# A change to a kernel

A Trainium2 kernel in Tile for eight cores. Each change is traced through the code before it is run; then its result is given, and at the end why.

## The inputs

From the reference program:

~~~python
D_MODEL = 2048
BATCH = 1
SEQ = 512
DEPTH = 1
POOL_WINDOWS = (2, 4, 8, 16)
POOL_GROUPS = 4
POOL_GROUP_DIM = D_MODEL // 16
POOL_WIDTH = POOL_GROUPS * POOL_GROUP_DIM
GDN_HEAD_DIM = 128
GDN_HEADS = (3 * D_MODEL // 8) // GDN_HEAD_DIM
GDN_WIDTH = GDN_HEADS * GDN_HEAD_DIM
GDN_CONV = 4
GDN_CHUNK = 64
LRU_BLOCK_DIM = 128
LRU_WIDTH = D_MODEL - POOL_WIDTH - GDN_WIDTH
LRU_BLOCKS = LRU_WIDTH // LRU_BLOCK_DIM
LRU_CONV = 4
LRU_C = 8.0
IN_SIZES = (POOL_WIDTH, GDN_WIDTH, GDN_WIDTH, GDN_WIDTH, GDN_WIDTH, GDN_HEADS, GDN_HEADS, LRU_WIDTH, LRU_WIDTH)
IN_COLS = POOL_WIDTH + 4 * GDN_WIDTH + 2 * GDN_HEADS + 2 * LRU_WIDTH
D_FF = 3 * D_MODEL
FFN_CONV = 3
EPS = 1e-6
kernel_name = 'hymba_pool_gdn_rglru_convffn'
~~~

The reference program's inputs, by name, type and shape, before any split over the cores:

~~~text
x: bfloat16 [1, 512, 2048]
norm1_w: bfloat16 [1, 2048]
w_in: bfloat16 [1, 2048, 5132]
pool_w: bfloat16 [1, 4, 128, 128]
pool_b: bfloat16 [1, 4, 128]
pool_scale: bfloat16 [1, 512]
gdn_conv_w: bfloat16 [1, 4, 2304]
gdn_a_log: bfloat16 [1, 6]
gdn_dt_bias: bfloat16 [1, 6]
gdn_norm_w: bfloat16 [1, 128]
lru_conv_w: bfloat16 [1, 4, 768]
lru_conv_b: bfloat16 [1, 768]
lru_wa: bfloat16 [1, 6, 128, 128]
lru_ba: bfloat16 [1, 768]
lru_wx: bfloat16 [1, 6, 128, 128]
lru_bx: bfloat16 [1, 768]
lru_lambda: bfloat16 [1, 768]
w_out: bfloat16 [1, 2048, 2048]
norm2_w: bfloat16 [1, 2048]
ffn_up: bfloat16 [1, 2048, 12288]
ffn_conv_w: bfloat16 [1, 3, 6144]
ffn_down: bfloat16 [1, 6144, 2048]
final_norm_w: bfloat16 [2048]
~~~

## The kernel

This version passes the check below. Parts that the changes do not touch are left out, as marked.

~~~python
import numpy as np
import ml_dtypes
from concourse import mybir
import concourse.bass as bass
from concourse.mybir import AluOpType as A, ActivationFunctionType as F
BF = mybir.dt.bfloat16
F32 = mybir.dt.float32
GROUPS = [list(range(8))]
ALL8 = ("core_a", "core_b", "hbm")
LEVELS = (1, 2, 4, 8, 16, 32, 64)
EPS = 1e-6
def input_shard_spec():
    return {
        "x": (None, ALL8, None),
        "w_out": (None, None, ALL8),
        "ffn_down": (None, ALL8, None),
        "ffn_conv_w": (None, None, ALL8),
    }
def const_tables():
    p = np.arange(128)[:, None]
    q = np.arange(128)[None, :]
    ident = (p == q)
    cb1 = np.stack([ident, p <= q], 1).astype(ml_dtypes.bfloat16)
    masks = []
    for b in LEVELS:
        masks.append(((p // b) % 2 == 0) & (q // b == p // b + 1))
    for b in LEVELS[:-1]:
        masks.append(((q // b) % 2 == 0) & (p // b == q // b + 1))
    cb2 = np.stack(masks, 1).astype(ml_dtypes.bfloat16)
    sel = np.zeros((128, 4, 64))
    for j in range(4):
        for k in range(128):
            sel[k, j, 4 * (k % 16) + j] = 1
    m16 = np.zeros((128, 64), np.float32)
    for a in range(64):
        for b in range(64):
            if a // 4 == b // 4:
                m16[a, b] = 1
    m8 = (p // 8 == q // 8).astype(np.float32)
    absel = np.zeros((12, 6, 2), np.float32)
    for h in range(6):
        absel[h, h, 0] = 1
        absel[6 + h, h, 1] = 1
    band = np.zeros((8, 128, 3, 256))
    for c in range(8):
        w, base, t0 = (2, 4, 8, 16)[c % 4], 192 * (c // 4), 256 * (c // 4)
        for t in range(t0, t0 + 256):
            for s in range(max(0, t - w + 1), t + 1):
                band[c, (s - base) % 128, (s - base) // 128, t - t0] += 1.0 / min(t + 1, w)
            band[c, (t - base) % 128, (t - base) // 128, t - t0] -= 1
    return dict(cb1=cb1, cb2=cb2, sel=sel.astype(ml_dtypes.bfloat16), m16=m16, m8=m8, absel=absel,
                band=band.astype(ml_dtypes.bfloat16))
def kernel(tc, ins, outs):
    nc = tc.nc
    out = outs[0][0]
    V, S, G, T = nc.vector, nc.scalar, nc.gpsimd, nc.tensor
    dma = nc.sync.dma_start
    tabs = {k: nc.inline_tensor(v, name="tab_" + k) for k, v in const_tables().items()}
    pid = nc.sync.partition_id()
    h6 = pid % 6
    p4 = pid % 4
    vpid = nc.vector.partition_id()
    vhalf = vpid // 4
    win = ins["w_in"][0].rearrange("(k p) f -> p k f", p=128)
    up = ins["ffn_up"][0].rearrange("(k p) f -> p k f", p=128)
    with (
        tc.sbuf_pool(name="keep", bufs=1) as keep,
        tc.psum_pool(name="ps", bufs=1) as pp,
        tc.manual_schedule(engines={mybir.EngineType.Activation, mybir.EngineType.SP, mybir.EngineType.PE, mybir.EngineType.DVE, mybir.EngineType.Pool}),
    ):
        cnt = [0]
        def bank(i, dtype=F32, shape=None):
            cnt[0] += 1
            if shape is None:
                shape = [128, 512] if dtype == F32 else [128, 1024]
            return pp.tile(shape, dtype, name="bk%d_%d" % (i, cnt[0]), tag="bank%d" % i)
        rot = [0]
        def mm(dtype=F32, shape=None, at=None):
            rot[0] = (rot[0] + 1) % 4 if at is None else at
            return bank(rot[0], dtype, shape)
        fixed = {"k": 1, "xr": 2, "q": 1, "v": 3, "gr": 2, "z": 2}
        cfixed = {"k": 3, "xr": 0, "q": 1, "v": 3}
        kt = lambda shape, dtype, name: keep.tile(shape, dtype, name=name, tag=name)
        cb1 = kt([128, 2, 128], BF, "cb1")
        ident, trib = cb1[:, 0, :], cb1[:, 1, :]
        ones = kt([128, 128], BF, "ones")[:]
        onesf = kt([128, 128], F32, "onesf")[:]
        sel = kt([128, 4, 64], BF, "sel")
        m16 = kt([64, 64], F32, "m16")
        absel = kt([12, 2], F32, "absel")
        eps_t = kt([128, 5], F32, "eps_t")
        prmA = kt([16, 128], BF, "prmA")
        prmB = kt([25, 128], BF, "prmB")
        n1r = kt([16, 128], BF, "n1r")
        n1 = kt([128, 16], F32, "n1")
        PA = kt([128, 16], F32, "PA")
        PT = kt([128, 25], F32, "PT")
        y2_all = kt([128, 16, 512], BF, "y2_all")
        yl_all = y2_all[:, 0:8]
        yp_all = y2_all[:, 8:12].rearrange("p a f -> p (a f)").rearrange("p (r t) -> p r t", r=8)
        n2r = kt([2, 128], BF, "n2r")
        yg_all = kt([128, 2, 8, 256], BF, "yg_all")
        x1_all = [kt([128, 2, 8, 256], BF, "x1_all0"), kt([128, 8, 512], BF, "x1_all1")]
        ss_all = kt([8, 512], F32, "ss_all")
        xr64 = kt([64, 8, 256], BF, "xr64")
        xo = kt([64, 8, 256], BF, "xo")
        wout = kt([128, 16, 256], BF, "wout")
        upw = [[kt([128, 16, 256], BF, "upw%d_%d" % (gv, i)) if i < 1 else None for i in range(3)] for gv in range(2)]
        x1T = kt([128, 2, 512], BF, "x1T")
        early_cm = tc.sbuf_pool(name="early", bufs=1, reuse_waits="tile")
        early = early_cm.__enter__()
        shared = {"xt": "P0", "dua": "P0", "la": "P0", "ssr": "P0", "dla": "P1",
                  "m2": "P1", "sq": "P2", "tr": "P2", "nth": "P3", "wab": "P3",
                  "lnm": "P4", "lno": "P4", "lnt_k": "P4", "bi": "P5", "x1q": "P5", "yp": "tq",
                  "w_k": "W0", "w_gr": "W0", "w_xr": "W1", "w_z": "W1", "w_q": "W2", "w_pool": "W2",
                  "uT": "rk_k", "u": "sqt_k", "dT": "tv", "kkb": "dg2", "osq": "LB8", "th": "s_k", "tz": "skb", "tk": "kbT", "hh": "ti",
                  "qd": "raw_k", "sqt_q": "hTm0", "yg0": "UB32", "pob": "LB16", "yl": "LB32", "egI": "hTm1", "ro": "UB2", "gz": "UB4", "ogt": "UB8", "x1s0": "LB1", "x1s1": "LB2", "ggr": "UB16", "mh": "LB4"}
        et = lambda shape, dtype, name: early.tile(shape, dtype, name=name, tag=shared.get(name, name))
        xt = et([128, 1024], BF, "xt")
        wab = et([128, 16, 12], BF, "wab")
        wb = {n: et([128, 16, 128], BF, "w_" + n) for n in ("q", "k", "v", "xr")}
        cb2 = et([128, 13, 128], BF, "cb2")
        band = et([128, 3, 256], BF, "band")
        poolw = et([128, 128], BF, "poolw")
        wawx = et([128, 2, 128], BF, "wawx")
        alog = et([128, 2], BF, "alog")
        hTm = [et([128, 4, 2, 64], BF, "hTm%d" % i) for i in range(2)]
        hT = [et([128, 8, 8, 64], BF, "hT%d" % i) for i in range(2)]
        ab_all = et([12, 8, 64], F32, "ab_all")
        rs = et([128, 8, 64], F32, "rs")
        xin = ins["x"][0]
        for h in range(2):
            dma(out=xt[64 * h:64 * h + 64, :], in_=xin[:, 1024 * h:1024 * h + 1024])
        S.dma_start(out=cb1[:], in_=tabs["cb1"][:, :, :])
        S.dma_start(out=n1r[:], in_=ins["norm1_w"][0].rearrange("(k p) -> k p", p=128))
        S.preload_act_table_set("natural_log_exp_and_others")
        c0 = 128 * h6
        dma(out=wab[:], in_=win[:, :, 3584:3596])
        dma(out=wb["k"][:], in_=win[:, :, bass.ds(1280 + 128 * h6, 128)])
        dma(out=prmA[0:12, :], in_=ins["gdn_conv_w"][0].rearrange("t (j h c) -> t j h c", j=3, c=128)[:, :, bass.ds(h6, 1), :].rearrange("t j a c -> (t j a) c"))
        dma(out=prmA[12:16, :], in_=ins["lru_conv_w"][0][:, bass.ds(c0, 128)])
        dma(out=absel[:], in_=tabs["absel"][:, bass.ds(h6, 1), :].rearrange("p a b -> p (a b)"))
        dma(out=alog[:, 0:1], in_=ins["gdn_a_log"][0:1, bass.ds(h6, 1)].partition_broadcast(128).rearrange("p a b -> p (a b)"))
        dma(out=alog[:, 1:2], in_=ins["gdn_dt_bias"][0:1, bass.ds(h6, 1)].partition_broadcast(128).rearrange("p a b -> p (a b)"))
        def load_up(gv, i, t):
            dma(out=t[:], in_=up[:, :, bass.ds(6144 * gv + 256 * i + 768 * pid, 256)])
        def load_w(name, src):
            wb[name] = et([128, 16, 128], BF, "w_" + name)
            dma(out=wb[name][:], in_=src)
        G.memset(onesf, 1.0)
        G.memset(ones, 1.0)
        V.memset(eps_t[:, 4:5], 4 * EPS)
        V.memset(eps_t[:, 0:1], EPS)
        V.memset(eps_t[:, 1:2], 1.0)
        V.memset(eps_t[:, 2:3], float(np.log(0.25)))
        V.memset(eps_t[:, 3:4], 512 * EPS * EPS)
        eps1, one1, lnquart, epsq, eps4 = (eps_t[:, i:i + 1] for i in range(5))
        cc_cm = tc.collective(
            replica_groups=GROUPS,
            shared_outs=[hT[0][:], hT[1][:], rs[:], ab_all[:], xo[:], yl_all, yp_all, yg_all[:], x1_all[0][:], x1_all[1][:], ss_all[:]],
            sems=13)
        cc = cc_cm.__enter__()
        sems = iter(cc.sems)
        def bcast(dst, src, **kw):
            s = next(sems)
            inc = cc.remote_dma_broadcast_einops(dst, src, remote_sem=s, **kw)
            cc.wait_inc(s, inc, acquire=[dst])
        sq = et([128, 1024], BF, "sq")
        ssx = et([128, 1], F32, "ssx")
        fold = et([128, 64], F32, "fold")
        fss = et([128, 64], F32, "fss")
        lrs = et([128, 64], F32, "lrs")
        rso = et([128, 64], F32, "rso")
        S.activation(sq[:], xt[:], F.Square, accum_out=ssx[:])
        V.tensor_tensor(fold[:], ident[:, 0:64], ident[:, 64:128], A.add)
        pst = [bank(6, BF), bank(4, BF)]
        pn = bank(5, BF)
        for b in range(8):
            T.transpose(pst[b // 4][:, 128 * (b % 4):128 * (b % 4) + 128], xt[:, 128 * b:128 * b + 128], ident)
            if b == 3:
                T.transpose(pn[:, 0:16], n1r[:], ident[0:16, 0:16])
        V.tensor_copy(n1[:], pn[:, 0:16])
        n1v = n1[:].rearrange("p (h b) -> p b h", h=2)
        for i in range(2):
            V.tensor_tensor(hTm[i][:], pst[i][:, 0:512].rearrange("p (b h r) -> p b h r", b=4, h=2),
                            n1v[:, 4 * i:4 * i + 4, :].unsqueeze(3).to_broadcast([128, 4, 2, 64]), A.mult)
        for i in range(2):
            bcast(hT[i][:], hTm[i][:].rearrange("p b h r -> p (b h) r"), repeat="R p k f -> S p R k f")
        pwarm = bank(3)
        def warm(n):
            for _ in range(n):
                T.matmul(pwarm[:], lhsT=ident, rhs=xt[:, 0:512], start=True, stop=True)
        warm(3)
        V.tensor_scalar(fss[:], fold[:], ssx[:], None, A.mult)
        pss0 = bank(5)
        T.matmul(pss0[:, 0:64], lhsT=onesf, rhs=fss[:], start=True, stop=True)
        S.activation(lrs[:], pss0[:, 0:64], F.Ln, scale=1.0 / 2048, bias=eps1)
        S.activation(rso[:], lrs[:], F.Exp, scale=-0.5)
        bcast(rs[:], rso[:], repeat="R p f -> S p R f")
        psab = bank(7)
        for k in range(16):
            T.matmul(psab[0:12, 0:64], lhsT=wab[:, k, :], rhs=hTm[(k % 8) // 4][:, k % 4, k // 8, :], start=(k == 0), stop=(k == 15))
        warm(9)
        abm = et([12, 64], F32, "abm")
        V.tensor_tensor(abm[:], psab[0:12, 0:64], rso[0:12, :], A.mult)
        bcast(ab_all[:], abm[:], repeat="R p f -> S p R f")
        rsf = rs[:].rearrange("p r f -> p (r f)")
        for r, nm in ((1, "lru_conv_b"), (2, "lru_ba"), (3, "lru_bx"), (4, "lru_lambda")):
            dma(out=prmB[r:r + 1, :], in_=ins[nm][0:1, bass.ds(c0, 128)])
        dma(out=prmB[0:1, :], in_=ins["gdn_norm_w"][0:1, :])
        dma(out=prmB[5:6, :], in_=ins["pool_b"][0][bass.ds(p4, 1), :])
        dma(out=prmB[6:7, :], in_=ins["pool_scale"][0:1, bass.ds(128 * p4, 128)])
        dma(out=prmB[7:25, :], in_=ins["ffn_conv_w"][0].rearrange("t (m c) -> (t m) c", c=128))
        V.tensor_copy(wb["xr"][0:1, 0, 0:1], abm[0:1, 0:1])
        dma(out=wb["xr"][:], in_=win[:, :, bass.ds(3596 + 128 * h6, 128)])
        dma(out=cb2[:], in_=tabs["cb2"][:, :, :])
        dma(out=wb["q"][:], in_=win[:, :, bass.ds(512 + 128 * h6, 128)])
        dma(out=wb["v"][:], in_=win[:, :, bass.ds(2048 + 128 * h6, 128)])
        dma(out=wawx[:, 0, :], in_=ins["lru_wa"][0][bass.ds(h6, 1)].rearrange("a p c -> (a p) c"))
        dma(out=wawx[:, 1, :], in_=ins["lru_wx"][0][bass.ds(h6, 1)].rearrange("a p c -> (a p) c"))
        pprm = bank(5, BF)
        T.transpose(pprm[:, 0:16], prmA[:], ident[0:16, 0:16])
        V.tensor_copy(PA[:], pprm[:, 0:16])
        dg = et([128, 16, 128], BF, "dg")
        for j in (1, 0, 2):
            for t in range(4):
                V.tensor_scalar(dg[:, 4 * j + t, :], ident, PA[:, 3 * t + j:3 * t + j + 1], None, A.mult)
        for t in range(4):
            V.tensor_scalar(dg[:, 12 + t, :], ident, PA[:, 12 + t:13 + t], None, A.mult)
        col = lambda i: PT[:, i:i + 1]
        raw = {}
        for n in ("k", "q", "v", "xr"):
            raw[n] = et([128, 515], BF, "raw_" + n)
            G.memset(raw[n][:, 0:3], 0.0)
        pj = {}
        korder = [k for i in range(2) for k in range(16) if (k % 8) // 4 == i]
        def proj_part(n, a, b):
            if a == 0:
                pj[n] = mm(at=fixed.get(n))
            for i in range(a, b):
                k = korder[i]
                T.matmul(pj[n][:], lhsT=wb[n][:, k, :], rhs=hT[(k % 8) // 4][:, :, (k % 4) * 2 + k // 8, :], start=(i == 0), stop=(i == 15))
        def evac_raw(n):
            dst = raw[n][:, 3:515] if n in ("k", "q", "v", "xr") else raw[n][:]
            V.tensor_tensor(dst, pj[n][:], rsf, A.mult)
        pcv_ = {}
        def conv4(name, j):
            p = mm(at=cfixed[name])
            for t in range(4):
                T.matmul(p[:], lhsT=dg[:, 4 * j + t, :], rhs=raw[name][:, t:t + 512], start=(t == 0), stop=(t == 3))
            pcv_[name] = p
        units = []
        def xr_done():
            load_w("z", win[:, :, bass.ds(2816 + 128 * h6, 128)])
            dma(out=xr64[:], in_=xin.rearrange("r (s f) -> r s f", s=8))
        rsw = et([128, 5, 64], F32, "rsw")
        hTw = [et([128, 5, 8, 64], BF, "hTw%d" % i) for i in range(2)]
        def q_done():
            for i in range(2):
                if i == 0:
                    dma(out=rsw[:], in_=rs[:, bass.ds(3 * (pid // 4), 5), :])
                dma(out=hTw[i][:], in_=hT[i][:, bass.ds(3 * (pid // 4), 5), :, :])
            load_w("pool", win[:, :, bass.ds(128 * p4, 128)])
            dma(out=band[:], in_=tabs["band"][bass.ds(pid, 1)].rearrange("a p b c -> (a p) b c"))
            dma(out=poolw[:], in_=ins["pool_w"][0][bass.ds(p4, 1)].rearrange("a p c -> (a p) c"))
            dma(out=wout[:], in_=ins["w_out"][0].rearrange("(k p) f -> p k f", p=128))
            dma(out=n2r[:], in_=ins["norm2_w"][0].rearrange("(k p) -> k p", p=128)[bass.ds(2 * pid, 2), :])
            dma(out=sel[:], in_=tabs["sel"][:, :, :])
            dma(out=m16[:], in_=tabs["m16"][0:64, :])
            for gv in range(2):
                load_up(gv, 0, upw[gv][0])
        xc = et([128, 512], BF, "xc")
        gr = et([128, 512], BF, "gr")
        gw = et([128, 512], F32, "gw")
        zz = et([128, 512], BF, "zz")
        raw["gr"], raw["z"] = gr, zz
        uT = et([128, 320], BF, "uT")
        pg2 = {}
        def gates():
            for i, n in enumerate(("r", "i")):
                pg2[n] = mm(at=2 if n == "r" else 0)
                T.matmul(pg2[n][:], lhsT=wawx[:, i, :], rhs=xc[:], start=True, stop=True)
        def pool_part(a, b):
            if a == 0:
                pj["pool"] = mm(at=1)
            for i in range(a, b):
                k = korder[i]
                T.matmul(pj["pool"][:, 0:320], lhsT=wb["pool"][:, k, :], rhs=hTw[(k % 8) // 4][:, :, (k % 4) * 2 + k // 8, :],
                         start=(i == 0), stop=(i == 15))
        def conv_part(name, j, a, b):
            if a == 0:
                pcv_[name] = mm(at=cfixed[name])
            for t in range(a, b):
                T.matmul(pcv_[name][:], lhsT=dg[:, 4 * j + t, :], rhs=raw[name][:, t:t + 512], start=(t == 0), stop=(t == 3))
        U2 = lambda n, i, done=None: lambda: (proj_part(n, 2 * i, 2 * i + 2), done() if done and i == 7 else None)
        U8 = lambda n, done=None: [U2(n, i, done) for i in range(8)]
        C2 = lambda n, j: [lambda: conv_part(n, j, 0, 2), lambda: conv_part(n, j, 2, 4)]
        vv_, gg_, zz_ = U8("v"), U8("gr"), U8("z")
        cv_ = C2("v", 2)
        units += U8("xr", xr_done) + U8("q", q_done) + vv_[:2] + C2("xr", 3) + vv_[2:4] + [gates] + C2("q", 0) + vv_[4:] + gg_[:3]
        units += cv_ + gg_[3:] + [lambda a=a: pool_part(a, a + 2) for a in range(0, 16, 2)] + zz_
        ui = [0]
        def fill(n):
            for _ in range(n):
                units[ui[0]]()
                ui[0] += 1
        proj_part("k", 0, 12)
        gs = et([128, 20, 4], F32, "gs")
        gb = et([128, 3, 4], BF, "gb")
        gcol = lambda i: gs[:, i, :]
        pab = bank(4)
        abf = ab_all[:].rearrange("p r f -> p (r f)")
        pabv = pab[:, 0:8].rearrange("p (n c) -> p n c", c=2)
        proj_part("k", 12, 16)
        for n in range(4):
            T.matmul(pabv[:, n, :], lhsT=abf[:, 128 * n:128 * n + 128], rhs=absel[:], start=True, stop=True)
        fill(2)
        load_w("gr", win[:, :, bass.ds(4364 + 128 * h6, 128)])
        al = et([128, 4], F32, "al")
        XA, XN, AB, E1, L1, SPL, GG, GC, GL, NB, EB, BE, EG, KBS, KDS, EGL, VBS, GH = range(18)
        V.tensor_copy(al[:, 0:2], alog[:])
        S.activation(al[:, 2:3], al[:, 0:1], F.Exp)
        V.tensor_scalar(gcol(XA), pabv[:, :, 0], al[:, 1:2], None, A.add)
        V.tensor_scalar(gcol(NB), pabv[:, :, 1], -1.0, 80.0, A.mult, A.min)
        V.tensor_scalar(gcol(XN), gcol(XA), -1.0, None, A.mult)
        V.tensor_tensor(gcol(AB), gcol(XA), gcol(XN), A.max)
        V.tensor_scalar(al[:, 3:4], al[:, 2:3], -1.0, None, A.mult)
        evac_raw("k")
        S.activation(gcol(E1), gcol(AB), F.Exp, scale=-1.0)
        S.activation(gcol(EB), gcol(NB), F.Exp)
        S.activation(gcol(L1), gcol(E1), F.Ln, bias=one1)
        S.preload_act_table_set("exp_and_others")
        V.scalar_tensor_tensor(gcol(SPL), gcol(XA), 0.0, gcol(L1), A.max, A.add)
        V.tensor_scalar(gcol(GG), gcol(SPL), al[:, 3:4], None, A.mult)
        V.tensor_copy(gb[:, 0, :], gcol(GG))
        V.tensor_copy(gcol(GH), gb[:, 0, :])
        V.tensor_tensor(gb[:, 1, :], gcol(GG), gcol(GH), A.subtract)
        V.tensor_scalar(gcol(EB), gcol(EB), 1.0, None, A.add)
        V.reciprocal(gcol(BE), gcol(EB))
        V.tensor_copy(gb[:, 2, :], gcol(BE))
        conv4("k", 1)
        pg = bank(5)
        for i in range(2):
            T.matmul(pg[:, 0:4], lhsT=trib, rhs=gb[:, i, :], start=(i == 0), stop=(i == 1))
        for i in range(2):
            T.matmul(pg[:, 4:8], lhsT=ones, rhs=gb[:, i, :], start=(i == 0), stop=(i == 1))
        pgr = bank(6)
        for n in range(4):
            for i in range(2):
                T.matmul(pgr[:, 128 * n:128 * n + 128], lhsT=gb[:, i, n:n + 1].to_broadcast([128, 128]), rhs=trib, start=(i == 0), stop=(i == 1))
        pbr = bank(7)
        for n in range(4):
            T.matmul(pbr[:, 128 * n:128 * n + 128], lhsT=gb[:, 2, n:n + 1].to_broadcast([128, 128]), rhs=ident, start=True, stop=True)
        V.tensor_copy(gs[:, GC:GC + 2, :], pg[:, 0:8].rearrange("p (a b) -> p a b", a=2))
        fill(1)
        tk = et([128, 512], BF, "tk")
        sk = et([128, 512], BF, "s_k")
        S.activation(tk[:], pcv_["k"][:], F.Tanh, scale=0.5)
        S.preload_act_table_set("natural_log_exp_and_others")
        V.scalar_tensor_tensor(sk[:], tk[:], 1.0, pcv_["k"][:], A.add, A.mult)
        def l2norm_a(n, src, bk):
            sqt = et([128, 512], BF, "sqt_" + n)
            V.tensor_tensor(sqt[:], src[:], src[:], A.mult)
            pss = bank(bk)
            T.matmul(pss[:], lhsT=ones, rhs=sqt[:], start=True, stop=True)
            return pss
        pssk = l2norm_a("k", sk, 4)
        dua = et([128, 4, 128], F32, "dua")
        dla = et([128, 4, 128], F32, "dla")
        skb = et([128, 512], BF, "skb")
        for n in range(4):
            V.tensor_scalar(dla[:, n, :], pgr[:, 128 * n:128 * n + 128], gs[:, GC, n:n + 1], 0.0, A.subtract, A.max)
        relu_u = lambda n: S.activation(dua[:, n, :], pgr[:, 128 * n:128 * n + 128], F.Relu, scale=-1.0, bias=gs[:, GC, n:n + 1])
        V.tensor_tensor(skb[:], sk[:], pbr[:], A.mult)
        fill(2)
        pprm2 = mm(BF, at=0)
        T.transpose(pprm2[:, 0:25], prmB[:], ident[0:25, 0:25])
        V.tensor_copy(PT[:], pprm2[:, 0:25])
        V.tensor_tensor(gcol(KDS), gcol(GL), gcol(GC), A.subtract)
        lp = et([128, 8], F32, "lp")
        hb = et([128, 4], F32, "hb")
        V.tensor_scalar(lp[:, 0:1], col(4), -1.0, None, A.mult)
        V.tensor_tensor(lp[:, 1:2], lp[:, 0:1], col(4), A.max)
        V.tensor_scalar(hb[:, 0:2], PT[:, 2:4], 0.5, None, A.mult)
        V.tensor_scalar(hb[:, 2:3], PT[:, 0:1], 0.5, None, A.mult)
        V.tensor_tensor(hb[:, 3:4], PT[:, 5:6], PT[:, 6:7], A.mult)
        DU = et([128, 4, 128], BF, "DU")
        DL = et([128, 4, 128], BF, "DL")
        DUi = et([128, 4, 128], BF, "DUi")
        eGr = et([128, 512], BF, "eGr")
        bc4 = lambda m: m.unsqueeze(1).to_broadcast([128, 4, 128])
        lnt = et([128, 512], F32, "lnt_k")
        rk = et([128, 512], BF, "rk_k")
        fill(4)
        S.activation(lnt[:], pssk[:], F.Ln, bias=eps4)
        S.activation(rk[:], lnt[:], F.Exp, scale=-0.5)
        kT = et([128, 512], BF, "n_k")
        kbT = et([128, 512], BF, "kbT")
        V.tensor_tensor(kT[:], sk[:], rk[:], A.mult)
        V.tensor_tensor(kbT[:], skb[:], rk[:], A.mult)
        S.activation(DL[:], dla[:], F.Exp, scale=-1.0)
        for n in range(4):
            relu_u(n)
        S.activation(DU[:], dua[:], F.Exp, scale=-1.0)
        pkkL, pkkU = bank(5), bank(4)
        for n in range(4):
            c = slice(128 * n, 128 * n + 128)
            T.matmul(pkkL[:, c], lhsT=kbT[:, c], rhs=kT[:, c], start=True, stop=True)
        for n in range(4):
            c = slice(128 * n, 128 * n + 128)
            T.matmul(pkkU[:, c], lhsT=kT[:, c], rhs=kbT[:, c], start=True, stop=True)
        kkb = et([128, 4, 128], BF, "kkb")
        S.activation(kkb[:], pkkU[:].rearrange("p (n t) -> p n t", n=4), F.Copy)
        pkt = bank(7, BF)
        for n in range(4):
            c = slice(128 * n, 128 * n + 128)
            T.transpose(pkt[:, c], kT[:, c], ident)
        UB, LB = {}, {}
        for b in LEVELS[:-1]:
            UB[b] = et([128, 4, 128], BF, "UB%d" % b)
            LB[b] = et([128, 4, 128], BF, "LB%d" % b)
        U = et([128, 4, 128], BF, "U")
        L = et([128, 4, 128], BF, "L")
        R = et([128, 4, 128], BF, "R")
        Rt = et([128, 4, 128], BF, "Rt")
        LB[64] = L
        def lblock(e, b):
            e.tensor_tensor(LB[b][:], L[:], bc4(cb2[:, 7 + LEVELS.index(b), :]), A.mult)
        def ublock(e, b):
            e.tensor_tensor(UB[b][:], U[:], bc4(cb2[:, LEVELS.index(b), :]), A.mult)
        V.tensor_tensor(L[:], pkkL[:].rearrange("p (n t) -> p n t", n=4), DL[:], A.mult)
        lblock(V, 1)
        V.tensor_tensor(Rt[:], bc4(ident), LB[1][:], A.subtract)
        V.tensor_tensor(U[:], kkb[:], DU[:], A.mult)
        ublock(V, 1)
        V.tensor_tensor(R[:], bc4(ident), UB[1][:], A.subtract)
        for b in (2, 4, 8, 16, 32):
            lblock(G, b)
            ublock(G, b)
        G.memset(L[0:64, :, :], 0.0)
        G.memset(L[64:128, :, 64:128], 0.0)
        ktok = et([128, 4, 128], BF, "ktok")
        S.activation(ktok[:], pkt[:, 0:512].rearrange("p (n t) -> p n t", n=4), F.Copy)
        S.activation(lp[:, 2:3], lp[:, 1:2], F.Exp, scale=-1.0)
        S.activation(lp[:, 3:4], lp[:, 2:3], F.Ln, bias=one1)
        S.activation(eGr[:], pgr[:], F.Exp)
        S.activation(gcol(EG), gcol(GC), F.Exp)
        S.activation(gcol(KDS), gcol(KDS), F.Exp)
        S.activation(gcol(EGL), gcol(GL), F.Exp)
        S.preload_act_table_set("exp_and_others")
        V.tensor_tensor(gcol(KBS), gcol(BE), gcol(EG), A.mult)
        V.tensor_scalar(gcol(VBS), gcol(BE), 0.5, None, A.mult)
        V.scalar_tensor_tensor(lp[:, 4:5], lp[:, 0:1], 0.0, lp[:, 3:4], A.max, A.add)
        V.tensor_scalar(lp[:, 5:6], lp[:, 4:5], -4.0, None, A.mult)
        V.tensor_scalar(lp[:, 6:7], lp[:, 4:5], 4.0, None, A.mult)
        kv = et([128, 4, 256], BF, "kv")
        kd = et([128, 4, 128], BF, "kd")
        egI = et([128, 4, 128], BF, "egI")
        pb3 = lambda i: gs[:, i, :].unsqueeze(2).to_broadcast([128, 4, 128])
        fill(7)
        def inv_level(b, f1, f2, a1=None, d1=None, mid=None, d2=None):
            last = b == 64
            rows = R[:].rearrange("p n (j two b) -> p n j two b", two=2, b=b)
            rowst = Rt[:].rearrange("p n (j two b) -> p n j two b", two=2, b=b)
            py = bank(4, F32)
            pyv = py[:, 0:256].rearrange("p (n j b) -> p n j b", n=4, b=b)
            for n in range(4):
                T.matmul(pyv[:, n], lhsT=LB[b][:, n, :], rhs=rows[:, n, :, 1, :], start=True, stop=True)
            y = et([128, 4, 64], BF, "y%d" % (LEVELS.index(b) % 2))
            S.activation(y[:].rearrange("p n f -> p (n f)"), py[:, 0:256], F.Copy)
            if not last:
                pz = bank(5, F32)
                pzv = pz[:, 0:256].rearrange("p (n j b) -> p n j b", n=4, b=b)
                for n in range(4):
                    T.matmul(pzv[:, n], lhsT=UB[b][:, n, :], rhs=rowst[:, n, :, 0, :], start=True, stop=True)
                z = et([128, 4, 64], BF, "z%d" % (LEVELS.index(b) % 2))
                V.tensor_copy(z[:].rearrange("p n f -> p (n f)"), pz[:, 0:256])
            fill(f1)
            if a1:
                a1()
            if d1:
                d1()
            p1 = bank(6, F32)
            for n in range(4):
                T.matmul(p1[:, 64 * n:64 * n + 64], lhsT=Rt[:, n, :], rhs=y[:, n, :], start=True, stop=True)
            if not last:
                p2 = bank(7, F32)
                for n in range(4):
                    T.matmul(p2[:, 64 * n:64 * n + 64], lhsT=R[:, n, :], rhs=z[:, n, :], start=True, stop=True)
            V.tensor_tensor(rows[:, :, :, 1, :], rows[:, :, :, 1, :],
                            p1[:, 0:256].rearrange("p (n j b) -> p n j b", n=4, b=b), A.subtract)
            if not last:
                V.tensor_tensor(rowst[:, :, :, 0, :], rowst[:, :, :, 0, :],
                                p2[:, 0:256].rearrange("p (n j b) -> p n j b", n=4, b=b), A.subtract)
            if mid:
                mid()
            fill(f2)
            if d2:
                d2()
        tq, q2, tv, v2 = (et([128, 512], BF, n) for n in ("tq", "q2", "tv", "v2"))
        tr = et([128, 512], F32, "tr")
        ti = et([128, 512], BF, "ti")
        nth = et([128, 512], F32, "nth")
        la = et([128, 512], F32, "la")
        m2 = et([128, 512], F32, "m2")
        ixc = et([128, 512], BF, "ixc")
        qd = et([128, 512], BF, "qd")
        sqq = et([128, 512], BF, "sqt_q")
        att = et([128, 4, 128], BF, "att")
        mh = et([128, 512], BF, "mh")
        lnm = et([128, 512], F32, "lnm")
        bi = et([128, 512], F32, "bi")
        hh = et([128, 512], BF, "hh")
        th = et([128, 512], BF, "th")
        tz = et([128, 512], BF, "tz")
        st = {}
        def l2_a1():
            S.activation(xc[:], pcv_["xr"][:], F.Identity, bias=col(1))
        def l4_a1():
            S.activation(tr[:], pg2["r"][:], F.Tanh, scale=0.5, bias=hb[:, 0:1])
            S.activation(ti[:], pg2["i"][:], F.Tanh, scale=0.5, bias=hb[:, 1:2])
        def l4_d2():
            V.scalar_tensor_tensor(ixc[:], ti[:], 1.0, xc[:], A.add, A.mult)
            S.activation(tq[:], pcv_["q"][:], F.Tanh, scale=0.5)
        def l8_a1():
            S.activation(la[:], tr[:], F.Exp, scale=lp[:, 5:6], bias=lp[:, 5:6])
            S.activation(nth[:], tr[:], F.Tanh, scale=lp[:, 6:7], bias=lp[:, 6:7])
            G.tensor_tensor(m2[:], la[:], la[:], A.mult)
            G.tensor_tensor(m2[:], m2[:], nth[:], A.mult)
            G.tensor_tensor(m2[:], m2[:], nth[:], A.add)
            G.tensor_scalar(m2[:], m2[:], 1e-18, None, A.max)
        def l8_d1():
            V.scalar_tensor_tensor(q2[:], tq[:], 1.0, pcv_["q"][:], A.add, A.mult)
        def l16_a1():
            S.activation(sqq[:], q2[:], F.Square, scale=0.128)
            S.activation(tv[:], pcv_["v"][:], F.Tanh, scale=0.5)
            S.preload_act_table_set("natural_log_exp_and_others")
        def l16_d1():
            V.tensor_tensor(qd[:], q2[:], eGr[:], A.mult)
            V.tensor_tensor(DUi[:], DU[:], bc4(trib), A.mult)
            G.tensor_tensor(kv[:, :, 0:128], ktok[:], pb3(KBS), A.mult)
            bcast(xo[:], xr64[:], rearrange="R p S f -> S p R f")
        def l16_mid():
            st["pat"] = mm(at=0)
            for n in range(4):
                c = slice(128 * n, 128 * n + 128)
                T.matmul(st["pat"][:, c], lhsT=kT[:, c], rhs=q2[:, c], start=True, stop=True)
        def l16_d2():
            V.tensor_tensor(att[:], st["pat"][:].rearrange("p (n t) -> p n t", n=4), DUi[:], A.mult)
            V.scalar_tensor_tensor(v2[:], tv[:], 1.0, pcv_["v"][:], A.add, A.mult)
        def l32_a1():
            st["pvt"] = pvt = mm(BF, at=3)
            for n in range(4):
                c = slice(128 * n, 128 * n + 128)
                T.transpose(pvt[:, c], v2[:, c], ident)
            S.activation(lnm[:], m2[:], F.Ln)
            S.activation(mh[:], lnm[:], F.Exp, scale=0.5, bias=lnquart)
            S.preload_act_table_set("exp_and_others")
        def l32_d1():
            evac_raw("gr")
            V.tensor_tensor(kv[:, :, 128:256], st["pvt"][:, 0:512].rearrange("p (n t) -> p n t", n=4), pb3(VBS), A.mult)
            G.memset(mh[:, 0:1], 0.25)
            G.tensor_tensor(bi[:], mh[:], ixc[:], A.mult)
            G.tensor_tensor(kd[:], ktok[:], pb3(KDS), A.mult)
        cg = float(np.sqrt(2.0 / np.pi))
        def l32_d2():
            S.activation(gw[:], gr[:], F.Square, scale=float(np.sqrt(0.044715 * cg)))
        def l64_a1():
            for n in range(1, 3):
                S.activation(egI[:, n, :], ident, F.Copy, scale=gs[:, EGL, n:n + 1])
        def l64_d1():
            V.tensor_tensor_scan(hh[:], la[:], bi[:], 0.0, A.mult, A.add)
        yl = et([128, 512], BF, "yl")
        gr, zz = raw["gr"], raw["z"]
        inv_level(2, 2, 2, None, lambda: evac_raw("xr"), None, l2_a1)
        inv_level(4, 3, 3, l4_a1, lambda: evac_raw("q"), None, l4_d2)
        inv_level(8, 3, 3, l8_a1, l8_d1, None, lambda: evac_raw("v"))
        inv_level(16, 3, 3, l16_a1, l16_d1, l16_mid, l16_d2)
        inv_level(32, 3, 3, l32_a1, l32_d1, None, l32_d2)
        inv_level(64, 3, 3, l64_a1, l64_d1)
        V.scalar_tensor_tensor(gw[:], gw[:], cg, gr[:], A.add, A.mult)
        S.activation(th[:], gw[:], F.Tanh)
        V.tensor_tensor(uT[:], pj["pool"][:, 0:320], rsw[:].rearrange("p r f -> p (r f)"), A.mult)
        pw = [bank(4), bank(5)]
        wcu = et([128, 4, 256], BF, "wcu")
        for n in range(4):
            T.matmul(pw[n // 2][:, 256 * (n % 2):256 * (n % 2) + 256], lhsT=R[:, n, :], rhs=kv[:, n, :], start=True, stop=True)
        S.activation(wcu[:, 0:2, :], pw[0][:].rearrange("p (n t) -> p n t", n=2), F.Copy)
        V.scalar_tensor_tensor(gr[:], th[:], 1.0, gr[:], A.add, A.mult)
        V.tensor_copy(wcu[:, 2:4, :], pw[1][:].rearrange("p (n t) -> p n t", n=2))
# ... lines 591 to 596 left out
        AT = et([128, 2, 128], BF, "AT")
        for n in (1, 2):
            T.matmul(pA[:, 128 * n - 128:128 * n], lhsT=wc(n), rhs=kd[:, n, :], start=True, stop=True)
        V.tensor_tensor(AT[:], egI[:, 1:3, :], pA[:, 0:256].rearrange("p (n t) -> p n t", n=2), A.subtract)
        st_ps = [bank(7), bank(4), bank(7)]
        SS = et([128, 3, 128], BF, "SS")
        def state(n):
            T.matmul(st_ps[n][:, 0:128], lhsT=kd[:, n, :], rhs=uc(n), start=True, stop=(n == 0))
            if n:
                T.matmul(st_ps[n][:, 0:128], lhsT=AT[:, n - 1, :], rhs=SS[:, n - 1, :], start=False, stop=True)
            V.tensor_copy(SS[:, n, :], st_ps[n][:, 0:128])
# ... lines 608 to 620 left out
        Qe = et([128, 3, 128], BF, "Qe")
        V.tensor_tensor(Qe[:], qd[:, 128:512].rearrange("p (n t) -> p n t", n=3), pQ[:, 0:384].rearrange("p (n t) -> p n t", n=3), A.subtract)
        fill(2)
        state(2)
        evac_raw("z")
        pd = mm(at=3)
        for n in range(3):
# ... lines 628 to 645 left out
        yp = et([128, 256], BF, "yp")
        V.tensor_scalar(yp[:], py_[:, 0:256], col(5), col(6), A.add, A.mult)
        bcast(yp_all, yp[:], repeat="R p f -> S p R f")
        po1 = [bank(4), bank(7)]
        pieces = [(0, 0, 256), (0, 256, 256), (1, 0, 512)]
        def out_res(p):
            m, t0, tn = pieces[p]
            for r in range(tn // 64):
                T.matmul(po1[p][:, 64 * r:64 * r + 64], lhsT=xo[:, t0 // 64 + r, 128 * m:128 * m + 128], rhs=ident[0:64, 0:64], start=(r == 0), stop=False)
        def out_add(p, base, n, src, stop=False):
            m, t0, tn = pieces[p]
            for j in range(n):
                T.matmul(po1[p][:, 0:tn], lhsT=wout[:, base + j, 128 * m:128 * m + 128], rhs=src(j, t0, tn), start=False, stop=(stop and j == n - 1))
# ... lines 659 to 671 left out
        og = et([128, 512], BF, "ogt")
        V.scalar_tensor_tensor(og[:], pob[:], hb[:, 2:3], zz[:], A.mult, A.mult)
        yg = [et([128, 256], BF, "yg%d" % h) for h in range(2)]
        for h in range(2):
# ... lines 676 to 706 left out
        def up_mm(f, gv, m, h=None):
            for r in range(8):
                w = upw[gv][f // 2][:, 2 * r + m, 128 * (f % 2):128 * (f % 2) + 128]
                if m == 1:
                    T.matmul(pf[f, gv][:], lhsT=w, rhs=x1_all[1][:, r, :], start=False, stop=(r == 7))
                elif h is None:
                    T.matmul(pf[f, gv][:].rearrange("p (h t) -> p h t", h=2), lhsT=w, rhs=x1_all[0][:, :, r, :], start=(r == 0), stop=False)
                else:
                    T.matmul(pf[f, gv][:, 256 * h:256 * h + 256], lhsT=w, rhs=x1_all[0][:, h, r, :], start=(h == 0 and r == 0), stop=False)
# ... lines 716 to 732 left out
        lt = lambda shape, dtype, name: late.tile(shape, dtype, name=name, tag=name)
# ... lines 734 to 751 left out
        dma(out=down[:], in_=ins["ffn_down"][0].rearrange("(k p) f -> p k f", p=128))
        dma(out=m8[:], in_=tabs["m8"][:, :])
        for i in range(16):
            dma(out=fnw8[8 * i:8 * i + 8, :], in_=ins["final_norm_w"].rearrange("(c f) -> c f", c=8))
            dma(out=fnw[4 * i:4 * i + 4, :], in_=ins["final_norm_w"].rearrange("(j f) -> j f", j=4))
        act = [lt([128, 512], BF, "act%d" % f) for f in range(6)]
        for f in range(6):
# ... lines 759 to 763 left out
            if f == 2:
# ... lines 765 to 775 left out
                V.tensor_copy(x1r[:].rearrange("p i c -> p (i c)"), px[:])
                V.tensor_copy(x1pad[:, bass.ds(vpid * 256, 256)], x1r[:, 3, :])
            todo = [(g, v, m, h) for m, h in ((1, None),) for g in range(2) for v in range(2)] if f == 1 else [(f, v, m, None) for v in range(2) for m in range(2)]
            for t in todo:
                up_mm(*t)
        for f in range(6):
# ... lines 782 to 784 left out
            V.tensor_tensor(gp[:, 2:514], pgv[0][:], r2[:], A.mult)
            w3 = lambda t: col(7 + 6 * t + f)
            cv = lt([128, 512], BF, "cv%d" % (f % 2))
            V.tensor_scalar(cv[:], gp[:, 2:514], w3(2), None, A.mult)
# ... lines 789 to 797 left out
        with tc.collective(replica_groups=GROUPS, shared_outs=e3v + [e3[3]] + [t[:] for t in e4 + e4h], sems=12) as cc:
# ... lines 799 to 825 left out
            def send(t):
                part = parts[t]
                own = part[:, bass.ds(vpid * 256, 256)]
                V.tensor_tensor(own, own, x1r[:, t, :], A.add)
                s = next(sems)
                inc = cc.remote_dma_broadcast_einops(e3v[t], part[:].rearrange("p (c f) -> p c f", c=8), remote_sem=s, rearrange="R (S i) c f -> S (i c) R f")
                cc.wait_inc(s, inc, acquire=[e3v[t]])
            def mid_a(t):
                a1 = lt([128, 4, 256], F32, "a1")
                fs = lt([128, 4], F32, "gs%d" % t)
                V.tensor_tensor(a1[:], e3v[t][:, 0:4], e3v[t][:, 4:8], A.add)
                V.tensor_tensor(a1[:, 0:2], a1[:, 0:2], a1[:, 2:4], A.add)
                V.tensor_tensor(a1[:, 0], a1[:, 0], a1[:, 1], A.add)
                S.activation(a1[:, 2], a1[:, 0], F.Square, accum_out=fs[:, 0:1])
                fins[t] = (a1, fs)
# ... lines 841 to 853 left out
            def final_a(t):
                pf = fins[t] = bank(4 + 2 * (t % 2))
                for j in range(4):
                    T.matmul(pf[0:64, :], lhsT=sel[:, j, :], rhs=e3[t][:, 512 * j:512 * j + 512], start=(j == 0), stop=(j == 3))
                fs = lt([64, 4], F32, "fs%d" % t)
                fsq = lt([64, 512], BF, "fsq%d" % (t % 2))
                S.activation(fsq[:], pf[0:64, :], F.Square, accum_out=fs[:, 0:1])
                fins[t] = (pf, fs)
# ... lines 862 to 891 left out
~~~

## The check

Each version is built for the chip and then run in the instruction-level simulator with its race detector on. The run must end, and the outputs must be finite and agree with the reference within bounds. A version can fail by a data race, a semaphore race, a deadlock, NaN or inf, wrong values, a read of memory that it has not written, or a refusal by the build. The simulator fills memory that was never written with NaN and refuses most reads of bytes that still belong to an earlier tile. Tile gives a tile its slot at its first write; tiles of one tag take their slots in the order in which the code first writes them, while other ready work may be reordered; a deadlock over slots is found when the kernel is built. The race detector takes semaphore waits and drains, with what follows from them, as order. Queue order serves between TensorE's matmuls and transposes, except in the row-tile case below; on another engine it does not order a compute instruction's write after an earlier compute instruction's read, whatever the distance. It also counts as data races, when nothing orders them, two engines on one PSUM bank and 32-partition quadrant, reads included; two matmuls from different row tiles of one tiling mode into one bank and quadrant; and two Pool instructions in which different Q7 cores both read or both write the same 16 partitions, the cores being counted from each operand's start partition. A wait on an engine's compute instruction covers its earlier compute instructions. Most reads of SBUF or PSUM bytes last written under another tensor's name are refused, padding included.

## Change 1, to the kernel above

~~~diff
--- before.py
+++ after.py
@@ -190,7 +190,7 @@
         def warm(n):
             for _ in range(n):
                 T.matmul(pwarm[:], lhsT=ident, rhs=xt[:, 0:512], start=True, stop=True)
-        warm(3)
+        warm(4)
         V.tensor_scalar(fss[:], fold[:], ssx[:], None, A.mult)
         pss0 = bank(5)
         T.matmul(pss0[:, 0:64], lhsT=onesf, rhs=fss[:], start=True, stop=True)
@@ -205,16 +205,16 @@
         V.tensor_tensor(abm[:], psab[0:12, 0:64], rso[0:12, :], A.mult)
         bcast(ab_all[:], abm[:], repeat="R p f -> S p R f")
         rsf = rs[:].rearrange("p r f -> p (r f)")
+        V.tensor_copy(wb["xr"][0:1, 0, 0:1], abm[0:1, 0:1])
+        dma(out=wb["xr"][:], in_=win[:, :, bass.ds(3596 + 128 * h6, 128)])
+        dma(out=cb2[:], in_=tabs["cb2"][:, :, :])
+        dma(out=wb["q"][:], in_=win[:, :, bass.ds(512 + 128 * h6, 128)])
         for r, nm in ((1, "lru_conv_b"), (2, "lru_ba"), (3, "lru_bx"), (4, "lru_lambda")):
             dma(out=prmB[r:r + 1, :], in_=ins[nm][0:1, bass.ds(c0, 128)])
         dma(out=prmB[0:1, :], in_=ins["gdn_norm_w"][0:1, :])
         dma(out=prmB[5:6, :], in_=ins["pool_b"][0][bass.ds(p4, 1), :])
         dma(out=prmB[6:7, :], in_=ins["pool_scale"][0:1, bass.ds(128 * p4, 128)])
         dma(out=prmB[7:25, :], in_=ins["ffn_conv_w"][0].rearrange("t (m c) -> (t m) c", c=128))
-        V.tensor_copy(wb["xr"][0:1, 0, 0:1], abm[0:1, 0:1])
-        dma(out=wb["xr"][:], in_=win[:, :, bass.ds(3596 + 128 * h6, 128)])
-        dma(out=cb2[:], in_=tabs["cb2"][:, :, :])
-        dma(out=wb["q"][:], in_=win[:, :, bass.ds(512 + 128 * h6, 128)])
         dma(out=wb["v"][:], in_=win[:, :, bass.ds(2048 + 128 * h6, 128)])
         dma(out=wawx[:, 0, :], in_=ins["lru_wa"][0][bass.ds(h6, 1)].rearrange("a p c -> (a p) c"))
         dma(out=wawx[:, 1, :], in_=ins["lru_wx"][0][bass.ds(h6, 1)].rearrange("a p c -> (a p) c"))
@@ -314,7 +314,11 @@
         proj_part("k", 12, 16)
         for n in range(4):
             T.matmul(pabv[:, n, :], lhsT=abf[:, 128 * n:128 * n + 128], rhs=absel[:], start=True, stop=True)
+        evac_raw("k")
+        warm(3)
+        conv4("k", 1)
         fill(2)
+        warm(2)
         load_w("gr", win[:, :, bass.ds(4364 + 128 * h6, 128)])
         al = et([128, 4], F32, "al")
         XA, XN, AB, E1, L1, SPL, GG, GC, GL, NB, EB, BE, EG, KBS, KDS, EGL, VBS, GH = range(18)
@@ -325,7 +329,6 @@
         V.tensor_scalar(gcol(XN), gcol(XA), -1.0, None, A.mult)
         V.tensor_tensor(gcol(AB), gcol(XA), gcol(XN), A.max)
         V.tensor_scalar(al[:, 3:4], al[:, 2:3], -1.0, None, A.mult)
-        evac_raw("k")
         S.activation(gcol(E1), gcol(AB), F.Exp, scale=-1.0)
         S.activation(gcol(EB), gcol(NB), F.Exp)
         S.activation(gcol(L1), gcol(E1), F.Ln, bias=one1)
@@ -338,7 +341,6 @@
         V.tensor_scalar(gcol(EB), gcol(EB), 1.0, None, A.add)
         V.reciprocal(gcol(BE), gcol(EB))
         V.tensor_copy(gb[:, 2, :], gcol(BE))
-        conv4("k", 1)
         pg = bank(5)
         for i in range(2):
             T.matmul(pg[:, 0:4], lhsT=trib, rhs=gb[:, i, :], start=(i == 0), stop=(i == 1))
@@ -364,6 +366,7 @@
             pss = bank(bk)
             T.matmul(pss[:], lhsT=ones, rhs=sqt[:], start=True, stop=True)
             return pss
+        warm(2)
         pssk = l2norm_a("k", sk, 4)
         dua = et([128, 4, 128], F32, "dua")
         dla = et([128, 4, 128], F32, "dla")
@@ -375,15 +378,6 @@
         fill(2)
         pprm2 = mm(BF, at=0)
         T.transpose(pprm2[:, 0:25], prmB[:], ident[0:25, 0:25])
-        V.tensor_copy(PT[:], pprm2[:, 0:25])
-        V.tensor_tensor(gcol(KDS), gcol(GL), gcol(GC), A.subtract)
-        lp = et([128, 8], F32, "lp")
-        hb = et([128, 4], F32, "hb")
-        V.tensor_scalar(lp[:, 0:1], col(4), -1.0, None, A.mult)
-        V.tensor_tensor(lp[:, 1:2], lp[:, 0:1], col(4), A.max)
-        V.tensor_scalar(hb[:, 0:2], PT[:, 2:4], 0.5, None, A.mult)
-        V.tensor_scalar(hb[:, 2:3], PT[:, 0:1], 0.5, None, A.mult)
-        V.tensor_tensor(hb[:, 3:4], PT[:, 5:6], PT[:, 6:7], A.mult)
         DU = et([128, 4, 128], BF, "DU")
         DL = et([128, 4, 128], BF, "DL")
         DUi = et([128, 4, 128], BF, "DUi")
@@ -402,6 +396,15 @@
         for n in range(4):
             relu_u(n)
         S.activation(DU[:], dua[:], F.Exp, scale=-1.0)
+        V.tensor_copy(PT[:], pprm2[:, 0:25])
+        V.tensor_tensor(gcol(KDS), gcol(GL), gcol(GC), A.subtract)
+        lp = et([128, 8], F32, "lp")
+        hb = et([128, 4], F32, "hb")
+        V.tensor_scalar(lp[:, 0:1], col(4), -1.0, None, A.mult)
+        V.tensor_tensor(lp[:, 1:2], lp[:, 0:1], col(4), A.max)
+        V.tensor_scalar(hb[:, 0:2], PT[:, 2:4], 0.5, None, A.mult)
+        V.tensor_scalar(hb[:, 2:3], PT[:, 0:1], 0.5, None, A.mult)
+        V.tensor_tensor(hb[:, 3:4], PT[:, 5:6], PT[:, 6:7], A.mult)
         pkkL, pkkU = bank(5), bank(4)
         for n in range(4):
             c = slice(128 * n, 128 * n + 128)
~~~

### Trace

1. The hunks, in order.
 - `warm(3)` becomes `warm(4)`: one more matmul into `pwarm`, reading `ident` and `xt`.
 - The `wb["xr"]`, `cb2` and `wb["q"]` loads, with the `V.tensor_copy` into `wb["xr"]`, move ahead of the `prmB` loads on the SP queue.
 - After the `pabv` matmuls come `evac_raw("k")`, `warm(3)`, `conv4("k", 1)`, the old `fill(2)`, then `warm(2)`. These touch banks 1, 3 and 2, plus `raw_k`.
 - The old `evac_raw("k")` is removed.
 - The old `conv4("k", 1)` is removed.
 - `warm(2)` goes in before `l2norm_a("k", sk, 4)`.
 - The `PT`, `KDS`, `lp` and `hb` block moves from just after the `pprm2` transpose to after `S.activation(DU[:], ...)`.

2. Extra early warm matmul. `pwarm = bank(3)` is first written by this loop, each matmul with `start=True`. `xt` is filled by two loads and was read by the transposes. TensorE queue order covers repeated writes to one bank from one full row tile. This closes.

3. Load order. Does `prmB` or `wb["xr"]` have a reader that comes sooner now? `prmB` is read by `T.transpose(pprm2[:, 0:25], prmB[:], ...)`, much later. The stub copy into `wb["xr"]` still follows the write of `abm` and precedes the load over it. `w_xr` has tag W1, shared with `w_z`, whose load comes from `xr_done`, still after the `xr` projection. The order within W1 and W2 is unchanged, so this closes.

4. Early `evac_raw("k")`. It reads `pj["k"]` in bank 1 after the 16 steps (`proj_part("k", 0, 12)` and `proj_part("k", 12, 16)`), reads `rsf`, and writes `raw["k"][:, 3:515]`. Columns 0 to 2 come from the `G.memset`. The conv matmuls read `raw["k"][:, t:t + 512]`, t = 0..3, so columns 0 to 514, all written. `dg[:, 4..7]` are written earlier on V in the `j = 1` trip. The next bank 1 tile is `q`, at unit 8; by the later `fill(4)` units 0 to 8 have run (2 + 1 + 2 + 4 = 9), after the evacuation. No fault here.

5. Bank 3 around the moved convolution. `pwarm` is made once, by `pwarm = bank(3)`, with tag "bank3" in a pool with `bufs=1`. The convolution allocates with `p = mm(at=cfixed[name])`, and `cfixed = {"k": 3, ...}`, so `bank(3)` is called again: a second tile of tag "bank3". In the code as changed PE issues, in order: `warm(3)` into `pwarm`; four conv matmuls into the new bank 3 tile; two projection units into bank 2; `warm(2)` into `pwarm` again; later another `warm(2)`. Does the new tile get the single slot?

6. The slot goes to the conv tile at its first write, t = 0. It must first be released by `pwarm`, and a tile's release depends on all of its accessors. Those now include the two matmuls of the post-`fill(2)` `warm(2)` and the two before `l2norm_a`. Both sit behind the conv matmul on PE. PE is listed in `tc.manual_schedule(engines={...})`, so its instructions keep the written order. The conv matmul therefore waits for matmuls that wait behind it. Could `pwarm` have been refreshed in between? No: `warm` closes over the one name `pwarm`, and no printed line rebinds it.

7. In the unchanged kernel the last `pwarm` access is `warm(9)`, ahead of `conv4("k", 1)`, so there the release preceded the new first write. With `bufs=1` no second slot is available. The cycle holds on every schedule, as it is one queue waiting on itself.

8. Second `warm(2)`. It adds two accessors to `pwarm` after `sk` has been formed and closes the same cycle independently. Its reads of `xt` (tag P0) precede the first write of `dua`, also P0, by `relu_u(n)`, so P0 itself is in order.

9. Moved `PT` block. `pprm2` is in bank 0, written before `fill(4)`. Units 5 to 8 use banks 2 and 1, so nothing takes bank 0 before `V.tensor_copy(PT[:], ...)`. The printed readers of `lp`, `hb`, `col(...)` and `KDS` (`S.activation(lp[:, 2:3], ...)`, `hb` in `l4_a1`, `KDS` before `l32_d1`) all come later. `GL` and `GC` were written by the `gs[:, GC:GC + 2, :]` copy. This closes.

10. Weighing. The load moves, the early evacuation and the `PT` move hold. The bank 3 slot is requested by the `k` convolution while `pwarm` still has accesses to come on the same in-order queue. The forecast is a slot deadlock, found at build time, before any data could be wrong. The left-out lines (partly `down_mm`, `final_b`, `mid_b`) come far later and do not bear on it.

Verdict before the run: it deadlocks (chance of passing: 3 in 100).

### Result

The version deadlocked.

~~~text
concourse.bass_interp.DeadlockException: Deadlock detected!
Tile w_z_414 (needed by I-415, InstDMACopy from kernel.py::149) is waiting for a slot of tag 'W1' of pool 'early' (bufs=1); all of that tag's slots are held by w_xr_139.
Tile bk3_10_321 (needed by I-322, InstMatmult from kernel.py::250) is waiting for a slot of tag 'bank3' of pool 'ps' (bufs=1); all of that tag's slots are held by bk3_4_200.
If the tiles on a line above must be live at the same time, raise bufs= for their tag or give some of them another tag.
Core 0, ins I-323, InstMatmult from kernel.py::250 deadlocked waiting for instruction I-322, InstMatmult from kernel.py::250 to start in instruction I-323
Core 0, ins I-324, InstMatmult from kernel.py::250 deadlocked waiting for instruction I-323, InstMatmult from kernel.py::250 to start in instruction I-324
Core 0, ins I-327, InstMatmult from kernel.py::242 deadlocked waiting for instruction I-325, InstMatmult from kernel.py::250 to start in instruction I-327
Core 0, ins I-328, InstMatmult from kernel.py::242 deadlocked waiting for instruction I-327, InstMatmult from kernel.py::242 to start in instruction I-328
Core 0, ins I-329, InstMatmult from kernel.py::242 deadlocked waiting for instruction I-328, InstMatmult from kernel.py::242 to start in instruction I-329
Core 0, ins I-331, InstMatmult from kernel.py::192 deadlocked waiting for instruction I-330, InstMatmult from kernel.py::242 to start in instruction I-331
Core 0, ins I-332, InstMatmult from kernel.py::192 deadlocked waiting for instruction I-331, InstMatmult from kernel.py::192 to start in instruction I-332
Core 0, ins I-356, InstMatmult from kernel.py::346 deadlocked waiting for instruction I-332, InstMatmult from kernels/tile_own_a
~~~

## Trying a fix

Steps 5 and 6 found this fault: holder bk3_4_200 is `pwarm`, bk3_10_321 is the `k` convolution's tile, and I-331 and I-332 are the first late `warm(2)`. The W1 line follows from it. `pwarm` needs a bank without a new tile until its last access: bank 0.

~~~diff
--- before.py
+++ after.py
@@ -187,5 +187,5 @@
         for i in range(2):
             bcast(hT[i][:], hTm[i][:].rearrange("p b h r -> p (b h) r"), repeat="R p k f -> S p R k f")
-        pwarm = bank(3)
+        pwarm = bank(0)
         def warm(n):
             for _ in range(n):
~~~

The next tile of bank 0 is `pprm2`, written after the last `warm(2)` on the same PE queue, so its slot is released behind nothing later. No unit run before then takes bank 0, since five `xr` units use bank 2. Bank 3 is first taken by the `k` convolution. All five banks and the count of tiles are otherwise unchanged. The risk left is a fault in the moved loads or the `PT` block, which looks small. Chance of passing: 93 in 100.

The patched version passed the check.

The run confirms the cause: with `pwarm` in bank 0 the build orders every instruction and the check passes, though the patched version was not run on a chip. The patch cures the fault and gives up none of the change's lines or `warm` calls. "All five banks" in the forecast is wrong: the tags run from bank 0 to bank 7, and only banks 0 and 3 change use. No hunk was tested alone.

## Why change 1 failed

The deciding rule, that a tile keeps its slot until its last access, is Tile's own; the code's `bufs=1` leaves one slot for each bank tag, and `tc.manual_schedule` keeps PE in the written order. Before change 1, `warm(9)` was the last use of `pwarm` and preceded `conv4("k", 1)`, so the slot was released in time.

On a chip. The build stops while the instructions are being ordered, so no program exists and nothing reaches a chip.

The trace in hindsight. Steps 5 to 7 decided it, and the message confirms them. The unit counts hold on recount: 2 + 1 + 2 + 4 = 9 units after `fill(4)`, with unit 8 the first of `q`. Step 8 is also right that the second `warm(2)` alone would close the cycle.

The 'W1' wait was not foreseen. `w_z` waits for the `xr` matmuls that read `w_xr`, and these stand behind the blocked convolution on PE, so it does not count against the load order cleared in step 3. The patched version keeps the moved loads, the early `evac_raw("k")` and the moved `PT` block, so the result supports steps 3, 4 and 9 together. Nothing rested on a left-out line.

To carry over. When a change adds calls to a helper that writes one tile created outside it, find every later tile of that tag and check, with `bufs=1`, that no call of the helper has to wait for that tile's first write, as a call does that stands behind this write on one engine kept in the written order.
